# A change to a kernel

A Trainium2 kernel in raw Bass. Each change is traced through the code before it is run; then its result is given, and at the end why.

## The inputs

From the reference program:

~~~python
D_MODEL = 1024
BATCH = 1
SEQ = 512
DEPTH = 2
DN_HEADS = 4
DN_DK = 128
DN_DV = 128
DN_CONV = 4
DN_CHUNK = 64
DN_WIDTH = DN_HEADS * DN_DV
POOL_WINDOWS = (2, 4, 8, 16)
POOL_GROUP = 128
POOL_WIDTH = POOL_GROUP * len(POOL_WINDOWS)
SA_HEADS = 4
SA_HEAD_DIM = 128
SA_WIDTH = SA_HEADS * SA_HEAD_DIM
IDX_HEADS = 4
IDX_DIM = 64
TOPK_MAX = 256
Q_BLOCK = 128
ROPE_THETA = 10000.0
NORM_EPS = 1e-6
N_BRANCH = 3
BRANCH_WIDTH = 512
SPLIT_SIZES = (DN_WIDTH, DN_WIDTH, DN_WIDTH, DN_WIDTH, DN_HEADS, DN_HEADS,
               POOL_WIDTH, POOL_WIDTH,
               SA_WIDTH, SA_WIDTH, SA_WIDTH, SA_WIDTH, IDX_HEADS * IDX_DIM, IDX_DIM, IDX_HEADS,
               N_BRANCH * D_MODEL)
IN_WIDTH = sum(SPLIT_SIZES)
DEPTH_2 = 1
N_HEADS = 8
N_KV = 2
HEAD_DIM = 64
HPG = N_HEADS // N_KV
NSA_WIDTH = N_HEADS * HEAD_DIM
KV_WIDTH = N_KV * HEAD_DIM
ROPE_DIM = HEAD_DIM // 4
ROPE_THETA_2 = 500000.0
CMP_BLOCK = 32
CMP_STRIDE = 16
SLC_BLOCK = 64
N_SLC = 16
WINDOW = 512
def setup_inputs(seed=0):
    out = dict(first_inputs(seed))
    for name, value in second_inputs(seed + 1).items():
        if name != "x":
            out[name + "_2"] = value
    return out
def setup_inputs(seed=0):
    import zlib
    import numpy as np
    out = dict(_drawn_inputs(seed))
    spreads = {}
    factors = {'gate_b': 8.0,
     'dn_onorm': 5.524,
     'q_norm': 8.0,
     'k_norm': 8.0,
     'norm1_w_2': 8.0,
     'q_norm_w_2': 8.0,
     'k_norm_w_2': 21.816,
     'phi_k_pos_2': 64.0,
     'phi_v_pos_2': 194.68,
     'conv_b_2': 11.097,
     'lru_ba_2': 64.0,
     'lru_bx_2': 47.536,
     'norm2_w_2': 19.763}
    for name, (base, spread) in spreads.items():
        noise = np.random.default_rng([zlib.crc32(name.encode()), seed]).standard_normal(out[name].shape)
        drawn = base * np.exp(spread * noise) if base else spread * noise
        out[name] = jnp.asarray(drawn.astype(out[name].dtype))
    for name, factor in factors.items():
        out[name] = (out[name] * factor).astype(out[name].dtype)
    return out
~~~

## The kernel

This version passes the check below. Parts that the changes do not touch are left out, as marked.

~~~python
import math
from contextlib import ExitStack
import numpy as np
import concourse.bass as bass
from concourse import mybir
F32 = mybir.dt.float32
F32R = mybir.dt.float32r
ACT = mybir.ActivationFunctionType
ALU = mybir.AluOpType
AXX = mybir.AxisListType.X
T = 512
D = 1024
# ... lines 13 to 16 left out
U = 1024
# ... lines 18 to 101 left out
        elif kind in ("gq", "oq", "q2q", "o2q", "f1q"):
# ... lines 103 to 130 left out
        self.at, self.parts, self.n = {}, [], 0
# ... lines 132 to 134 left out
        self.at[name] = (self.n, self.n + a.shape[1])
# ... lines 136 to 139 left out
def rope_np(seq, dim, theta):
    inv = theta ** (-np.arange(0, dim, 2, dtype=np.float32) / np.float32(dim))
# ... lines 142 to 173 left out
def tables_b():
    c = Packed()
    inv = np.float32(500000.0) ** (-np.arange(8, dtype=np.float32) / np.float32(8))
# ... lines 177 to 192 left out
    at, n = {}, 0
# ... lines 194 to 201 left out
        at[name] = (n, n + k)
        n += k
    return at, n
def pack_columns(I):
    at, n = column_names()
# ... lines 207 to 234 left out
    put("lam", chunks(I["lru_lambda_2"][0]))
# ... lines 236 to 239 left out
    def then_inc(self, sem, n=1):
        return self
NOTHING = Nothing()
SHARED = {
    "pe_heads": "dn_mm tp gl h_g h_kk dn_up on_up qk_up h_w h_kv h_r h_uw sc_w sc_s sc_o on_mm",
    "pe_rows": "norm_mm qk_mm q2_mm k2_mm pl_mm lru_mm",
    "pe_attend": "sel_mm sp_s sp_t sp_o ns_s ns_t ns_o cm_s cm_t",
    "pe_compress": "ph_mm c_tr c_out ck_mm",
    "pe_tiles": "vtok vtok2 br nup",
    "act_small": "small_a lam_a f_sqa",
    "act_heads": "dn_hi on_hi dn_sq dn_r on_sq on_r egl gexp h_eg h_dt h_vb h_xt",
    "act_rows": "pl_p qk_sq qk_r qk_hi q2_sq q2_r k2_sq k2_r conv_0 conv2_0 conv_th zc_a pl_a ga_a gelu_a rec_a",
# ... lines 252 to 259 stand in the diff
    "dve_compress": "cz cg ck_n kcr",
    "dve_sums": "acc acc2 f_sq f_t",
}
SEM_OF = {step: name for name, steps in SHARED.items() for step in steps.split()}
class Counts:
# ... lines 265 to 279 left out
    def sig(self, name, *key, by=1):
        s = self.sem(name)
        if not name.startswith("free"):
            of = SEM_OF.get(name, name)
            self.n[of] = self.n.get(of, 0) + by
            if self.counting:
                assert (name, key) not in self.value, (name, key)
                self.value[(name, key)] = self.n[of]
        if self.counting:
            assert (name, key) not in self.used, (name, key)
            self.used.add((name, key))
        assert (name, key) in self.value, (name, key)
        return s, by
    def dma(self, name, *key):
        return self.sig(name, *key, by=16)
    def at(self, name, *key):
        return (None, 0) if self.counting else (self.sem(name), self.value[(name, key)])
    def nth(self, name, n):
        return (None, 0) if self.counting else (self.sem(name), n)
# ... lines 299 to 304 left out
    def wait_ge(self, sem, value):
        if self.e is not None and self.passed.get(sem.name, 0) < value:
            self.passed[sem.name] = value
            self.e.wait_ge(sem, value)
    def dma(self, out, in_):
        return NOTHING if self.e is None else self.e.dma_start(out, in_)
class Vec(Lane):
    def tt(self, out, a, b, op):
        return NOTHING if self.e is None else self.e.tensor_tensor(out, a, b, op)
    def ts(self, out, a, s1, op0, s2=None, op1=None):
        if self.e is None:
            return NOTHING
        if s2 is None:
            return self.e.tensor_scalar(out, a, s1, None, op0)
        return self.e.tensor_scalar(out, a, s1, s2, op0, op1)
    def stt(self, out, a, s, b, op0, op1):
        return NOTHING if self.e is None else self.e.scalar_tensor_tensor(out=out, in0=a, scalar=s, in1=b, op0=op0, op1=op1)
    def cp(self, out, a):
        return NOTHING if self.e is None else self.e.tensor_copy(out, a)
# ... lines 324 to 338 left out
    both = False
    def act(self, out, a, func, scale=1.0, bias=None, acc=None):
        if self.e is None:
            return NOTHING
        if func == ACT.Ln and not self.both:
            self.e.preload_act_table_set("natural_log_exp_and_others")
        if func in (ACT.Ln, ACT.Tanh):
            self.both = func == ACT.Ln
        kw = {}
        if bias is not None:
            kw["bias"] = bias
        if acc is not None:
            kw["accum_out"] = acc
        return self.e.activation(out, a, func, scale=scale, **kw)
    def cp(self, out, a):
        return NOTHING if self.e is None else self.e.activation(out, a, ACT.Copy)
    def tables(self):
        self.both = True
# ... lines 357 to 360 left out
        return NOTHING if self.e is None else self.e.matmul(out, lhsT, rhs, start=start, stop=stop, skip_group_check=share)
# ... lines 362 to 409 left out
def build(nc, units, consts, tabA, tabB, cols, poolw, lruw, phi1, phi2, x_in, x_out, cpack, apack, bpack):
# ... lines 411 to 420 left out
    sig, dma, at, nth = bk.sig, bk.dma, bk.at, bk.nth
    def done(*key):
        return at("unit", place[key])
# ... lines 424 to 481 left out
    def f2_bank(d, i):
        return ((0, 1, 2), (6, 7, 3))[d][(0, 1, 0, 2, 0, 1, 0)[i]]
# ... lines 484 to 490 left out
    banks = [ctx.enter_context(nc.psum_tensor(f"bank{i}", [128, 512], F32)) for i in range(8)]
    cst = sb("cst", [128, n_cst])
    identr = sb("identr", [128, 128], F32R)
    spreadr = sb("spreadr", [128, 5], F32R)
    sb("gaps", [128, 120])
    col = sb("col", [128, cols.shape[1]])
    colx = sb("colx", [128, 96])
# ... lines 498 to 521 left out
        L = Tiles()
# ... lines 523 to 525 left out
        L.yA = sb(f"yA{l}", [128, 4, T], stack=lay)
        L.bias3 = sb(f"bias{l}", [128, 256 + 384 + 512], stack=lay)
        L.wi = sb(f"wi{l}", [128, 4, 4], stack=lay)
        L.qi, L.ki = sb(f"qi{l}", [128, 2, T], stack=dn), sb(f"ki{l}", [128, T], stack=dn)
        L.rw = sb(f"rw{l}", [128, T], stack=dn)
        L.tpc = sb(f"tpc{l}", [128, 2, 4, 4], stack=dn)
        L.gcol = sb(f"gcol{l}", [128, 2, 4, 4], stack=dn)
        L.egl = sb(f"egl{l}", [128, 4, 4], stack=dn)
        L.qf, L.kf, L.vf = [sb(f"{n}f{l}", [128, 4, T], stack=dn) for n in "qkv"]
        L.hb2 = sb(f"hb{l}", [128, 24], stack=dn)
        L.aT = sb(f"aT{l}", [128, 4, 4, 128], stack=dtmp)
        L.lT = sb(f"lT{l}", [128, 4, 4, 128], stack=dtmp)
        L.kd = L.lT
        L.ik, L.iks = [L.lT[:, c, :, :].rearrange("p a b -> p (a b)") for c in range(2)]
        L.X0 = sb(f"X0{l}", [128, 4, 4, 128], stack=dtmp)
        L.vn, L.Sx = L.X0[:, 0, :, :], [L.X0[:, 1 + i, :, :] for i in range(2)]
        L.XT0 = sb(f"XT0{l}", [128, 4, 4, 128], stack=dtmp)
        L.Y = [sb(f"Y{e}{l}", [128, T], stack=dtmp) for e in range(2)]
        L.ER = sb(f"ER{l}", [128, 4, T], stack=dtmp)
        L.E, L.R = [L.ER[:, e, :] for e in range(2)], [L.ER[:, 2 + e, :] for e in range(2)]
        kv = sb(f"kv{l}", [128, 4, T], stack=dtmp)
        L.kb, L.vb = [kv[:, e, :] for e in range(2)], [kv[:, 2 + e, :] for e in range(2)]
        L.M, L.inv = kv[:, 0:2, :].rearrange("p a (j i) -> p (a j) i", i=32), kv[:, 2:4, :]
        L.X, L.XT = L.inv[:, 0, :].rearrange("p (i c) -> p i c", c=16), L.inv[:, 1, :].rearrange("p (c i) -> p c i", i=32)
        L.aa4 = L.E + L.R
        L.aa4k = [L.aT[:, c, :, :].rearrange("p a b -> p (a b)") for c in range(4)]
        L.m8s = sb(f"m8s{l}", [128, 8], stack=dtmp)
        L.scs = sb(f"scs{l}", [128, T], stack=dtmp)
        L.cdiag = sb(f"cdiag{l}", [128, 128], stack=dtmp)
        L.mix = [sb(f"mix{f}{l}", [128, T], F32R, stack=dtmp) for f in range(2)]
        L.gx = sb(f"gx{l}", [128, T], F32R, stack=dtmp)
        L.rmix = [L.gx, sb(f"rmix{l}", [128, T], F32R, stack=dtmp)]
# ... lines 558 to 561 left out
        L.rwr = sb(f"rwr{l}", [128, T], F32R, stack=dr)
        sb(f"dr_small{l}", [128, 80], stack=dr)
        sb(f"dr_q{l}", [128, 4, T], stack=dr)
        L.kfr, L.vfr = [sb(f"{n}fr{l}", [128, 4, T], F32R, stack=dr) for n in "kv"]
        sb(f"dr_heads{l}", [128, 24 + 13 * 1024 + 8 + 640], stack=dr)
        L.sq = [nacc, nr] + [sb(f"rsq{i}{l}", [128, T], stack=dr) for i in range(2)]
        dr.close()
        lr = ExitStack()
        L.Lxr = [sb(f"Lxr{l}{i}", [128, T], F32R, stack=lr) for i in range(3)]
        lr.close()
        L.Lx = [sb(f"Lx{l}{i}", [128, T], stack=p3) for i in range(3)]
        L.qs, L.ks = [sb(f"{n}{l}", [128, 4, T], stack=p3) for n in ("qs", "ks")]
        sb(f"gapa{l}", [128, 80], stack=p3)
        L.acc = sb(f"acc{l}", [128, 8, T], stack=p3)
        L.cdg = sb(f"cdg{l}", [128, 128], stack=p3)
        L.pw = sb(f"pw{l}", [128, 4, 128], stack=p3)
        L.m8 = sb(f"m8{l}", [128, 16], stack=p3)
        L.st2 = sb(f"stat{l}", [128, 8], stack=p3)
        L.gt = [sb(f"gt{l}0", [128, T], stack=p3)]
        sb(f"gapy{l}", [128, 104], stack=p3)
        L.yh, L.yl = [sb(f"{n}{l}", [128, 4, T], F32R, stack=p3) for n in ("yh", "yl")]
        L.vs, L.zc = [sb(f"{n}{l}", [128, 4, T], stack=p3) for n in ("vs", "zc")]
        L.Px = sb(f"Px{l}", [128, 5 * 384], stack=p3)
# ... lines 585 to 587 left out
        L.mh, L.ml = [sb(f"{n}{l}", [128, 8, T], F32R, stack=p4) for n in ("mh", "ml")]
# ... lines 589 to 597 left out
    gs = sb("gs", [128, 4, 24], stack=b2)
# ... lines 599 to 635 left out
    xt2 = sb("xt_2", [128, 8, T])
# ... lines 637 to 643 left out
    xts["A"], xts["B"] = xts[1], xt2
# ... lines 645 to 647 left out
    def C(name):
        a, b = cpack.at[name]
        return cst[:, a:b]
# ... lines 651 to 656 left out
    def K(name, i=0, rows=slice(0, 128)):
        return col[rows, names[name][0] + i:names[name][0] + i + 1]
    ident, ones, mean, blk, eps = C("ident"), C("ones"), C("mean"), C("blk"), C("eps")
    lc = colx[:, 8:48]
# ... lines 661 to 667 stand in the diff
    norm_of = {"in": "norm0", 0: "norm1", "A": "nrmA", "B": "nrmB"}
    feeds = {"in": "n0", 0: "n1", "A": "nA", "B": "nB"}
    blocks4 = [(h, b) for h in range(4) for b in range(4)]
# ... lines 671 to 674 left out
    G2 = [slice(0, 64), slice(64, 128)]
    quads = {"in": ("gq", 0), 0: ("gq", 1), "A": ("q2q",), "B": ("f1q",)}
    turn_of = {"in": 4, 0: 1, "A": 1, "B": 1}
    def quad_done(b, *key):
        return done(*key, 3) if b == 3 else at("quad", *key, b)
    def pass_done(k, *key):
        return done(*key, k // 2) if k % 2 else at("pass", *key, k)
# ... lines 682 to 702 left out
    def tensor_program(e):
# ... lines 704 to 711 left out
        def bank(b, *key):
            if held[b]:
                pe.wait_ge(*at(f"free{b}", *held[b]))
            held[b] = key
            bk.turn(f"free{b}", *key)
            return banks[b][:]
# ... lines 718 to 833 left out
        def delta(l):
# ... lines 835 to 873 left out
            def head(h, e):
# ... lines 875 to 877 left out
                pe.wait_ge(*at("h_n", l))
# ... lines 879 to 902 left out
                for i in range(4):
                    pe.mm(o[:, sq4(i)], L.R[e][:, sq4(i)], L.vb[e][:, sq4(i)], True, True)
                    t = pe.mm(o6[:, sq4(i)], L.kb[e][:, sq4(i)], L.R[e][:, sq4(i)], True, True)
                t.then_inc(*sig("h_uw", l, h))
                yield
            def state(n):
                ob = banks[5 + n % 2][:]
                for h in range(4):
                    pe.wait_ge(*at("h_qg", l, h))
                    t = pe.mm(ob[:, sq4(h)], L.Sx[(n - 1) % 2][:, h, :], L.qf[:, h, sq4(n)], False, True, share=True)
# ... lines 913 to 915 left out
            for n in range(4):
                if n > 0:
                    o = bank(4, "vn", l, n)
# ... lines 919 to 924 stand in the diff
                        state(n - 1)
                yield
                pe.wait_ge(*(at("free4", "vn", l, n) if n > 0 else at("vn0", l)))
# ... lines 928 to 933 stand in the diff
                for h in range(4):
                    t = pe.mm(ob[:, sq4(h)], L.vn[:, h, :], L.aT[:, h, n, :], h == 0, n == 0, share=True)
                if n == 0:
# ... lines 937 to 940 left out
        def select(l):
            L = layer[l]
            for b in range(1, 4):
                nk = 128 * (b + 1)
                yield from idle(SELECT[b - 1])
                for p in range(2):
                    pe.wait_ge(*at("ki", l))
                    pe.wait_ge(*at("qi", l, p))
                    for e in range(2):
                        r = slice(64 * e, 64 * e + 64)
                        t = pe.mm(bank(2 + e, "sel", l, b, 2 * p + e)[:, 0:nk], L.qi[r, p, sq4(b)], L.ki[r, 0:nk], True, True)
# ... lines 952 to 955 left out
        def front3(l):
            L, g = layer[l], f"n{l}"
            for j in range(4):
                n = take("v", l, j)
                for b in range(4):
# ... lines 961 to 968 left out
                    if j == 3 and b < 3:
                        t.then_inc(*sig("vtok", l, b))
# ... lines 971 to 1234 left out
        def merge3():
            for mp in range(4):
                n = take("nup", mp)
                for j in range(2):
                    m = 2 * mp + j
                    o = bank(4 + m % 4, "nu", m)
                    for k in range(4):
                        pe.wait_ge(*at("yl2", k))
                        t = prod3(o, n, slice(512 * j + 128 * k, 512 * j + 128 * k + 128), yh2[:, k, :], yl2[:, k, :], k == 0, k == 3)
                    t.then_inc(*(sig("nup", m) if j == 0 else sig("unit", n)))
        def second(q, d, i):
            n = take("f2", q, d, i)
            b, op = f2_bank(d, i), ("O1", "V1", "N2", "O2", "T3", "O3", "T4")[i]
            if i in (0, 1, 3):
                bank(b, "f2", q, d, {0: 6, 1: 5, 3: 3}[i])
            else:
                pe.wait_ge(*at("f2_part", q, d, {2: 0, 4: 2, 5: 1, 6: 4}[i]))
            for p in range(2):
                o = banks[b][:, 256 * p:256 * p + 256]
                for k in range(4):
                    pe.wait_ge(*at("fl", q, k, {"O3": "O2", "N2": "T3"}.get(op, op)))
                    xh, xl = f_at(op, k)
                    w = slice(512 * p + 128 * k, 512 * p + 128 * k + 128)
                    pe.mm(o, high_of(n)[:, w], xh, i in (0, 1, 3) and p == k == 0, False, True)
                    pe.mm(o, high_of(n)[:, w], xl, False, False, True)
                    t = pe.mm(o, low_of(n)[:, w], xh, False, k == 3, True)
            t.then_inc(*sig("unit", n))
        def ffn():
            for key in keys[FF:]:
                if key[0] == "f1":
                    for _ in tile(key, hidden_bank(*key[1:]), key, "nB"):
                        pass
# ... lines 1267 to 1289 left out
    def scalar_program(e):
        ac = Act(e)
# ... lines 1292 to 1322 left out
        def norm(w):
            key, g = quads[w], feeds[w]
            rooted, split_k = False, 0
            for j in range(5):
# ... lines 1327 to 1330 left out
                if not rooted and 2 * j >= turn_of[w]:
                    ac.wait_ge(*at("norm_mm", w))
                    ac.act(nr[:], banks[7][:], ACT.Ln, 1.0, eps).then_inc(*sig("free7", "norm", w))
                    ac.wait_ge(*at("free7", "norm", w))
                    ac.act(banks[7][:], nr[:], ACT.Exp, -0.5).then_inc(*sig("nrb", w))
                    ac.act(nr[:], nr[:], ACT.Exp, -0.5).then_inc(*sig("nr", w))
# ... lines 1337 to 1346 left out
        def gate(l, j):
            n, m, g, b = (1, 0, 2)[j // 8], j % 8, gate_at(j), gate_bank(j)
            bias = layer[l].hb2[:, 8 * n + m:8 * n + m + 1]
            if j < 4:
                ac.wait_ge(*at(f"free{j}", "gate", l, j))
                ac.act(tmp[g][:], tmp[g][:], ACT.Tanh, 0.5, bias).then_inc(*sig("gate0", l, j))
            else:
                ac.act(tmp[g][:], banks[b][:], ACT.Tanh, 0.5, bias).then_inc(*sig(f"free{b}", "gate", l, j))
        def front1(l):
# ... lines 1356 to 1360 left out
            for c in range(12):
                b = 4 + (c + 1) % 4
                cv, th = conv_tiles(c)
                ac.wait_ge(*done("p", l, 128 * c))
# ... lines 1365 to 1367 left out
                else:
                    ac.wait_ge(*at("conv_v", l, c - 2, 4))
                ac.act(cv[:], banks[b][:], ACT.Identity, K(f"conv{l}", 4 * c + 3), 0.0).then_inc(*sig("conv_0", l, c))
# ... lines 1371 to 1377 stand in the diff
                ac.act(th[:], cv[:], ACT.Tanh, 0.5).then_inc(*sig("conv_th", l, c))
                if c >= 4:
                    f, h = c // 4 - 1, c % 4
                    ac.wait_ge(*at("conv_v", l, c - 4, 4))
                    ac.act((L.aa4, L.aa4k)[f][h][:], (L.qf, L.kf)[f][:, h, :], ACT.Square, 0.5).then_inc(*sig("dn_sq", l, f, h))
        def proj(l):
            def index_q(c):
# ... lines 1385 to 1387 left out
                ac.wait_ge(*done("p", l, 5128 + 128 * c))
                ac.cp(x[:], banks[c][:]).then_inc(*sig(f"free{c}", "iq", l, c))
                yield
            def row(c):
                L, b, f, x = layer[l], row_bank(c), c // 4, row_tiles(c)[0]
                ac.wait_ge(*done("p", l, 3080 + 128 * c))
# ... lines 1394 to 1413 left out
            def gate_of(j):
                ac.wait_ge(*done(*gate_key(l, j)))
# ... lines 1416 to 1427 left out
        def delta(l):
            L, aa4 = layer[l], layer[l].aa4
            ac.wait_ge(*at("hb2", l))
            yield
            for f in range(2):
                ac.wait_ge(*at("dn_mm", l, f))
                rnorm(aa4[f][:], banks[4 + f][:], 4 + f, ("dn", l, f), "dn_r", l, f)
                ac.wait_ge(*at("dn_r", l, f))
# ... lines 1436 to 1446 stand in the diff
            ac.act(L.egl[:].rearrange("p b c -> p (b c)"), banks[5][:, 0:16], ACT.Exp).then_inc(*sig("egl", l))
            ac.wait_ge(*at("free5", "gl", l))
            ac.act(L.gcol[:, 1, :, :], L.gcol[:, 1, :, :], ACT.Exp).then_inc(*sig("gexp", l, 0))
            ac.act(L.gcol[:, 0, :, :], L.tpc[:, 0, :, :], ACT.Exp).then_inc(*sig("gexp", l, 1))
            yield
            for n in range(5):
                if n < 4:
# ... lines 1454 to 1457 left out
                    ac.act(L.Y[e][:], banks[4 + e][:], ACT.Exp).then_inc(*sig("h_eg", l, n))
                    ac.wait_ge(*at(f"free{4 + e}", "G", l, n))
                    ac.act(L.E[e][:], L.E[e][:], ACT.Exp).then_inc(*sig("h_dt", l, n))
                yield
            yield from idle(INVERSE - BACK + 6)
            ac.wait_ge(*at("inv", l, 31))
            ac.cp(L.XT, L.X.rearrange("p i c -> p c i")).then_inc(*sig("h_xt", l))
            ac.wait_ge(*at("h_xt", l))
            for f in range(2):
                ac.dma(invt_d[:, :, f, :].rearrange("n q c -> (n q) c"), L.inv[64 * f:64 * f + 64, 1, :]).then_inc(*dma("inverses_t", l, f))
# ... lines 1468 to 1475 left out
            def head(h, e):
# ... lines 1477 to 1480 left out
                ac.cp(L.Y[e][:], banks[s][:]).then_inc(*sig(f"free{s}", "W", l, h))
# ... lines 1482 to 1812 left out
        def merge3():
            for m in range(8):
                if m % 2 == 0:
                    take("nup", m // 2)
                ac.wait_ge(*done("c2", 3352 + 128 * 7))
                ac.wait_ge(*at("acc2", m))
                halve("mB", hh, acc2, m)
        def ffn():
            for n, part, jobs, at_edge in slots():
                for q, t in jobs:
                    if q > 0 or t >= 4:
                        x = 8 * q + t - 4
                        ac.wait_ge(*done("f1", q, t))
# ... lines 1826 to 1831 left out
                for q, t in jobs:
                    k, r, s = t // 2, tmp[t % 4], f_scratch(q, t // 2)
                    ac.wait_ge(*(done("f2", q - 1, 1, 6) if q > 0 else done("f1q", 3)))
# ... lines 1835 to 1846 left out
                if part is not None and part[0] == 3:
                    _, d, i = part
                    if i == 4:
                        ac.wait_ge(*at("f2_part", 3, d, 4))
                        ac.dma(x_out[:, 4 * d + 2:4 * d + 4, 256:512], xt2[:, 4 * d + 2:4 * d + 4, 256:512]).then_inc(*dma("out", d, i))
                    elif i == 5:
                        ac.wait_ge(*at(f"free{f2_bank(d, 3)}", "f2", 3, d, 3))
                        ac.wait_ge(*at(f"free{f2_bank(d, 5)}", "f2", 3, d, 5))
                        ac.dma(x_out[:, 4 * d:4 * d + 2, :], xt2[:, 4 * d:4 * d + 2, :]).then_inc(*dma("out", d, i))
                    elif i == 6:
                        ac.wait_ge(*at(f"free{f2_bank(d, 6)}", "f2", 3, d, 6))
                        ac.dma(x_out[:, 4 * d + 2:4 * d + 4, 0:256], xt2[:, 4 * d + 2:4 * d + 4, 0:256]).then_inc(*dma("out", d, i))
            ac.wait_ge(*nth("out", 16 * 6))
        ac.tables()
        half = U // 2
        ac.wait_ge(*at("first0"))
        ac.cp(wh[0][:, 0:half], stage[0][:, 0:half]).then_inc(*sig("hi_first"))
        ac.wait_ge(*at("norm_col"))
        for k in range(8):
            ac.wait_ge(*at(f"x{k - k % 2 if k > 1 else k}", "in"))
            raw_high("in", k)
            if k == 0:
                ac.wait_ge(*at("first1"))
                ac.cp(wh[0][:, half:U], stage[0][:, half:U]).then_inc(*sig("hi", 0))
# ... lines 1871 to 1878 left out
        for l in range(2):
# ... lines 1880 to 1883 left out
            ac.wait_ge(*done("br", l, 0, 3))
            ac.wait_ge(*at("free7", "C", l, 3))
# ... lines 1886 to 1889 left out
        lam = col[:, names["lam"][0]:names["lam"][1]]
        ac.act(lc[:, 0:8], lam, ACT.Abs).then_inc(*sig("lam_a", 0))
        ac.wait_ge(*at("lam_a", 0))
        ac.act(lc[:, 0:8], lc[:, 0:8], ACT.Exp, -1.0).then_inc(*sig("lam_a", 1))
        ac.wait_ge(*at("lam_a", 1))
        ac.act(lc[:, 0:8], lc[:, 0:8], ACT.Ln, 1.0, 1.0).then_inc(*sig("lam_a", 2))
# ... lines 1896 to 1904 left out
    def vector_program(e):
        dv = Vec(e)
# ... lines 1907 to 1916 left out
        def raw_low(w, k):
            dv.wait_ge(*at("xh", w, k))
            dv.stt(raw[w][1][:, k, :], xts[w][:, k, :], K(norm_of[w], k), raw[w][0][:, k, :].bitcast(F32), ALU.mult, ALU.subtract).then_inc(*sig("xl", w, k))
        def norm(w):
            x, g = xts[w], feeds[w]
            dv.wait_ge(*at("nrb", w))
            for k in range(9):
                if k < 8:
# ... lines 1925 to 1927 left out
                    dv.stt(tmp[k % 4][:], x[:, k, :], K(norm_of[w], k), banks[7][:], ALU.mult, ALU.mult).then_inc(*sig("hb", w, k))
# ... lines 1929 to 1931 left out
        def halve(g, low, high, acc, m):
            dv.wait_ge(*at("hh", g, m))
            dv.stt(low[:, m, :], acc[:, m, :], 0.5, high[:, m, :].bitcast(F32), ALU.mult, ALU.subtract).then_inc(*sig("hl", g, m))
# ... lines 1935 to 1946 left out
        def front1(l):
            L = layer[l]
            a, b = names[f"gateb{l}"]
            dv.ts(L.hb2[:], col[:, a:b], 0.5, ALU.mult).then_inc(*sig("hb2", l))
# ... lines 1951 to 1953 left out
                dv.tt(tmp[3 - j][:], banks[j][:], nr[:], ALU.mult).then_inc(*sig(f"free{j}", "gate", l, j))
            dv.set(L.rw[:], 0.0).then_inc(*sig("rw0", l))
            def small(c):
# ... lines 1957 to 1965 stand in the diff
                    index(L.ki[:], L.ik, L.iks, at("swapik", l, 4), "ki", l)
            for c in range(12):
                b = 4 + (c + 1) % 4
                cv, th = conv_tiles(c)
                dv.wait_ge(*at("conv_0", l, c))
                for i in range(1, 4):
                    if i > 1:
                        dv.wait_ge(*at("conv_v", l, c, i - 1))
                    t = dv.stt(cv[:, i:T], banks[b][:, 0:T - i], K(f"conv{l}", 4 * c + 3 - i), cv[:, i:T], ALU.mult, ALU.add)
# ... lines 1975 to 1977 left out
                dv.stt((L.qf, L.kf, L.vf)[c // 4][:, c % 4, :], th[:], 1.0, cv[:], ALU.add, ALU.mult).then_inc(*sig("conv_v", l, c, 4))
        def proj(l):
# ... lines 1980 to 1988 left out
            def row(c):
# ... lines 1990 to 1994 left out
                dv.stt(x[:], x[:], K(f"{w}n{l}"), TA("cosA"), ALU.mult, ALU.mult).then_inc(*sig("qk_n", l, c, 0))
                dv.stt(xs, xs, K(f"{w}swap{l}"), TA("sinA"), ALU.mult, ALU.mult).then_inc(*sig("qk_n", l, c, 1))
# ... lines 1997 to 2008 left out
        def mixed(mix, x, name, *key):
            dv.wait_ge(*at(f"{name}_hi", *key))
            dv.stt(mix[:], mix[:].bitcast(F32), C("later"), x[:], ALU.mult, ALU.subtract).then_inc(*sig(f"{name}_mix", *key))
        def delta(l):
# ... lines 2013 to 2016 left out
            for f in range(2):
# ... lines 2018 to 2021 left out
                for c in range(4):
                    x = (L.qf, L.kf)[f][:, c, :]
                    dv.stt(x, x, 0.5 * (1.0 if f else 128.0 ** -0.5), banks[4 + c][:], ALU.mult, ALU.mult).then_inc(*sig(f"free{4 + c}", "dn_row", l, f, c))
                if f == 0:
                    z1, z2 = L.Y
# ... lines 2027 to 2032 stand in the diff
                    dv.wait_ge(*at("small_v", l, 3))
                    dv.scan(L.rw[R1, :], C("reset")[R1, :], z1[R1, :], 0.0).then_inc(*sig("small_v", l, 4))
                    dv.wait_ge(*at("small_v", l, 4))
# ... lines 2036 to 2055 stand in the diff
                    s, E = 4 + n % 2, f4(L.E[n % 2][:])
                    dv.wait_ge(*at("h_eg", l, n))
# ... lines 2058 to 2072 stand in the diff
            prod, eye = L.E[0][:], L.inv[:, 0, :]
            dv.set(eye, 0.0).then_inc(*sig("inv", l, "zero"))
            dv.wait_ge(*at("inv", l, "zero"))
            dv.set(eye[0:64, 0:256:17], 1.0)
            dv.set(eye[64:128, 256:512:17], 1.0).then_inc(*sig("inv", l, 0))
# ... lines 2078 to 2080 left out
            for q in range(4):
                r = slice(32 * q, 32 * q + 32)
                t = dv.set(L.lT[r, :, :, r], 0.0)
            t.then_inc(*sig("h_n", l))
            dv.wait_ge(*at("blocks_in", l, 1))
            for j in range(31):
                n, w = 31 - j, min(j + 1, 16)
                p = prod[:, 0:n * w].rearrange("p (i c) -> p i c", c=w)
                dv.wait_ge(*at("inv", l, j))
                dv.tt(p, L.M[:, j, j + 1:32].unsqueeze(2).broadcast_to([128, n, w]), L.X[:, j, 0:w].unsqueeze(1).broadcast_to([128, n, w]), ALU.mult).then_inc(*sig("inv", l, "p", j))
                dv.wait_ge(*at("inv", l, "p", j))
                dv.tt(L.X[:, j + 1:32, 0:w], L.X[:, j + 1:32, 0:w], p, ALU.subtract).then_inc(*sig("inv", l, j + 1))
# ... lines 2093 to 2095 left out
            yield from idle(BACK)
            def head(h, e):
                s = 4 + e
                def column(j):
# ... lines 2100 to 2106 stand in the diff
                dv.tt(L.kd[:, h, :, :], f4(banks[6][:]), column(1), ALU.mult).then_inc(*sig("free6", "kt", l, h))
                yield
                for n in range(3):
                    dv.wait_ge(*at("h_r", l, h, n))
                    w = (128, 64, 32)[n]
                    part = lambda ap: ap[0:w, :, 128 - w:128]
                    dv.tt(part(f4(L.R[e][:])), part(L.XT0[:, h, :, :]), part(f4(banks[s][:])), ALU.subtract).then_inc(*sig(f"free{s}", "R", l, h, n))
# ... lines 2114 to 2117 left out
            u4 = L.vf[:].rearrange("p h (b d) -> p h b d", b=4)
            dv.ts(colx[:, 1:2], K(f"onorm{l}"), -0.25, ALU.mult).then_inc(*sig("hn", l))
            for n in range(4):
                if n == 0:
# ... lines 2122 to 2127 stand in the diff
                yield
                if n == 0:
                    dv.wait_ge(*at("sc_s", l, n))
                    dv.cp(L.Sx[0], f4(banks[7][:])).then_inc(*sig("free7", "S", l, n))
                elif n < 3:
# ... lines 2133 to 2135 left out
                    dv.tt(S, L.Sx[(n - 1) % 2], L.egl[:, n, :].unsqueeze(2).broadcast_to([128, 4, 128]), ALU.mult).then_inc(*sig("sc_e", l, n))
                    dv.wait_ge(*at("sc_s", l, n))
                    dv.wait_ge(*at("sc_e", l, n))
                    dv.tt(S, S, f4(banks[7][:]), ALU.add).then_inc(*sig("free7", "S", l, n))
                yield
        def select(l):
            L = layer[l]
            m8, sc = L.m8s[:], L.scs
            for b in range(1, 4):
# ... lines 2145 to 2147 left out
                for h in range(4):
                    o = banks[2 + h % 2][:, 0:nk]
                    dv.wait_ge(*at("sel_r", l, b, h))
                    if h == 0:
                        dv.wait_ge(*at("free4", "tp", l))
                        if b > 1:
                            dv.wait_ge(*at("sel", l, b - 1))
                        dv.ts(s, o, L.wi[:, b, 0:1], ALU.mult).then_inc(*sig("free2", "sel", l, b, h))
                    else:
                        dv.wait_ge(*at(f"free{3 - h % 2}", "sel", l, b, h - 1))
                        dv.stt(s, o, L.wi[:, b, h:h + 1], s, ALU.mult, ALU.add).then_inc(*sig(f"free{2 + h % 2}", "sel", l, b, h))
# ... lines 2159 to 2432 left out
        def nsa():
# ... lines 2434 to 2486 left out
            for c in range(4):
                dv.wait_ge(*at("yh2", c))
                dv.tt(yl2[:, c, :], onT[:, c, :], yh2[:, c, :].bitcast(F32), ALU.subtract).then_inc(*sig("yl2", c))
            yield
        def merge3():
            for m in range(8):
                b, g = 4 + m % 4, kept_tiles[m]
                dv.wait_ge(*at(f"free{m % 2}", "kept", m))
                dv.wait_ge(*(at("nup", m) if m % 2 == 0 else done("nup", m // 2)))
                dv.stt(g[:], g[:], 1.0, banks[b][:], ALU.add, ALU.mult).then_inc(*sig(f"free{b}", "nu", m))
# ... lines 2497 to 2500 left out
                    halve("mB", hl, hh, acc2, m - 1)
            halve("mB", hl, hh, acc2, 7)
        def combine(q, d, i):
            b = f2_bank(d, i)
            m, c = (4 * d, 4 * d + 2)[i in (1, 4, 6)], (0, 256)[i in (1, 2, 4, 5)]
            x = xt2[:, m:m + 2, c:c + 256]
            dv.wait_ge(*done("f2", q, d, i))
            if i in (3, 4, 5):
                dv.wait_ge(*at("f2_part", q, d, {3: 0, 4: 1, 5: 2}[i]))
            elif q > 0:
                j = {0: 3, 1: 4, 2: 5, 6: 6}[i]
                dv.wait_ge(*(at("f2_part", q - 1, d, 4) if j == 4 else at(f"free{f2_bank(d, j)}", "f2", q - 1, d, j)))
            op = ALU.subtract if i in (1, 4, 6) else ALU.add
            dv.tt(x, x, banks[b][:].rearrange("p (a b) -> p a b", a=2), op).then_inc(
                *(sig(f"free{b}", "f2", q, d, i) if i in (3, 5, 6) else sig("f2_part", q, d, i)))
        def weight_sum(n):
            if n >= n_units or keys[n][0] != "f2" or keys[n][3] not in (1, 2, 4, 5):
                return
            _, q, d, i = keys[n]
            of = lambda a: load_of["f2", q, d, a]
            p = (q, 0) if d else (q - 1, 1)
            if i == 1:
                if q + d > 0:
                    dv.wait_ge(*at("lod", place["f2", *p, 5]))
# ... lines 2525 to 2527 left out
            elif i == 2:
                dv.wait_ge(*landed(of("11")))
                dv.wait_ge(*at("w_sum", q, d, 1))
                if q + d > 0:
                    dv.wait_ge(*at("lod", place["f2", *p, 2]))
# ... lines 2533 to 2536 left out
            else:
                dv.wait_ge(*landed(of("12")))
                dv.wait_ge(*at("w_sum", q, d, 2))
                dv.wait_ge(*at("lod", place["f2", q, d, 1]))
                dv.tt(ws[0][:], ws[1][:], stage_of(of("12"))[:], ALU.add).then_inc(*sig("w_sum", q, d, 5))
        def weight_low(n):
            if n < n_units and by_dve(n):
                dv.wait_ge(*at("hi", n))
                dv.tt(low_of(n)[:], whole_of(n)[:], high_of(n)[:].bitcast(F32), ALU.subtract).then_inc(*sig("lod", n))
        def hidden(q, t):
            k, r, s = t // 2, tmp[t % 4], f_scratch(q, t // 2)
            b = hidden_bank(q, t)
            if q == 0 and t < 4:
                dv.wait_ge(*low("nB", 4 + t))
                dv.wait_ge(*quad_done(t, "f1q"))
                dv.stt(r[:], banks[t][:], 0.0, nr[:], ALU.max, ALU.mult).then_inc(*sig(f"free{t}", "f1", 0, t))
# ... lines 2553 to 2621 left out
        lam = col[:, names["lam"][0]:names["lam"][1]]
# ... lines 2623 to 2649 left out
    def pool_program(e):
# ... lines 2651 to 2716 left out
        half = U // 2
# ... lines 2718 to 2740 left out
    def sync_program(e):
# ... lines 2742 to 2876 left out
        half = U // 2
# ... lines 2878 to 2994 left out
~~~

## The check

Each version is built for the chip and then run in the instruction-level simulator with its race detector on. The run must end, and the outputs must be finite and agree with the reference within bounds. A version can fail by a data race, a semaphore race, a deadlock, NaN or inf, wrong values, a read of memory that it has not written, or a refusal by the build. The simulator fills memory that was never written with NaN and refuses most reads of bytes that still belong to an earlier tile. The race detector takes semaphore waits and drains, with what follows from them, as order. Queue order serves between TensorE's matmuls and transposes, except in the row-tile case below; on another engine it does not order a compute instruction's write after an earlier compute instruction's read, whatever the distance. It also counts as data races, when nothing orders them, two engines on one PSUM bank and 32-partition quadrant, reads included; two matmuls from different row tiles of one tiling mode into one bank and quadrant; and two Pool instructions in which different Q7 cores both read or both write the same 16 partitions, the cores being counted from each operand's start partition. A wait on an engine's compute instruction covers its earlier compute instructions. Most reads of SBUF or PSUM bytes last written under another tensor's name are refused, padding included.

## Change 1, to the kernel above

~~~diff
--- before.py
+++ after.py
@@ -252,8 +252,8 @@
     "act_attend": "sel_r sp_e ns_e cm_e gs_a",
     "act_compress": "cg_a ck_sq ck_r",
     "pool_zero": "vcz0 sC0",
-    "dve_small": "spreadr colx identr pick rw0 hb2 small_v hn gcol lam kz0 gs",
-    "dve_heads": "dn_mix g_hi g_mix h_e h_n h_k vn0 sc_e inv",
+    "dve_small": "spreadr colx identr pick rw0 hb2 small_v hn lam kz0 gs",
+    "dve_heads": "dn_mix g_hi g_mix h_gb h_n h_k vn0 sc_e inv",
     "dve_rows": "qi ki qk_n qk_o qk_mix q2_n q2r k2_n k2r rope conv_v conv2 gelu rec_v",
     "dve_attend": "top sel sp_r sp_n ns_r ns_n cm_v cm_n",
     "dve_pool": "pl_v pl_m pl_u pl_z yAg",
@@ -661,7 +661,7 @@
     f4 = lambda ap: ap.rearrange("p (a b) -> p a b", a=4)
     wide = lambda ap: ap.unsqueeze(1).broadcast_to([128, 4, 128])
     sq4 = lambda i: slice(128 * i, 128 * i + 128)
-    R0, R1 = slice(0, 4), slice(32, 40)
+    R0, R1, R2 = slice(0, 4), slice(32, 40), slice(0, 40)
     Q4 = [slice(32 * q, 32 * q + 32) for q in range(4)]
     order = [8 * n + m for n in (1, 0, 2) for m in range(8)]
     bias_at = (0, 0, 256, 640)
@@ -919,6 +919,9 @@
                     pe.wait_ge(*at("free6", "w", l, 3))
                     pe.wait_ge(*at("free7", "S", l, n - 1))
                     for h in range(4):
+                        if n == 1 and h == 2:
+                            t.then_inc(*sig("sc_w", l, n, "half"))
+                            o = bank(6, "vn", l)
                         t = pe.mm(o[:, sq4(h)], L.kf[:, h, sq4(n)], L.Sx[(n - 1) % 2][:, h, :], True, True)
                     t.then_inc(*sig("sc_w", l, n))
                     if n > 1:
@@ -928,6 +931,8 @@
                 if n < 3:
                     Sb = bank(7, "S", l, n)
                     for h in range(4):
+                        if n == 1 and h == 2:
+                            pe.wait_ge(*at("free6", "vn", l))
                         t = pe.mm(Sb[:, sq4(h)], L.kd[:, h, n, :], L.vn[:, h, :], True, True)
                     t.then_inc(*sig("sc_s", l, n))
                 ob = bank(5 + n % 2, "yA", l, n)
@@ -1371,7 +1376,6 @@
                 if c == 0:
                     ac.wait_ge(*done("small", l))
                     ac.cp(L.ik[64:128, :], banks[4][64:128, :]).then_inc(*sig("ik", l))
-                    ac.act(L.scs[R0, :], banks[4][R0, :], ACT.Tanh, 0.5).then_inc(*sig("small_a", l, 0))
                 if c < 11:
                     take("p", l, 128 * (c + 1))
                 ac.wait_ge(*at(f"free{b}", "conv", l, c))
@@ -1436,11 +1440,11 @@
                 ac.cp(L.mix[f][:], aa4[f][:]).then_inc(*sig("dn_hi", l, f))
             z1, z2 = L.Y
             ac.wait_ge(*at("small_v", l, 1))
-            ac.act(z2[R1, :], z1[R1, :], ACT.Abs).then_inc(*sig("small_a", l, 1))
+            ac.act(z2[R2, :], z1[R2, :], ACT.Abs).then_inc(*sig("small_a", l, 1))
             ac.wait_ge(*at("small_a", l, 1))
-            ac.act(z2[R1, :], z2[R1, :], ACT.Exp, -1.0).then_inc(*sig("small_a", l, 2))
+            ac.act(z2[R2, :], z2[R2, :], ACT.Exp, -1.0).then_inc(*sig("small_a", l, 2))
             ac.wait_ge(*at("small_a", l, 2))
-            ac.act(z2[R1, :], z2[R1, :], ACT.Ln, 1.0, 1.0).then_inc(*sig("small_a", l, 3))
+            ac.act(z2[R2, :], z2[R2, :], ACT.Ln, 1.0, 1.0).then_inc(*sig("small_a", l, 3))
             ac.act(colx[R1, 0:1], K(f"alog{l}", 0, R1), ACT.Exp).then_inc(*sig("small_a", l, 4))
             yield from idle(6)
             ac.wait_ge(*at("gl", l))
@@ -1957,9 +1961,8 @@
                 if c == 0:
                     dv.wait_ge(*done("small", l))
                     dv.wait_ge(*at("rw0", l))
+                    dv.cp(L.Y[0][0:32, :], banks[4][0:32, :])
                     dv.ts(L.Y[0][R1, :], banks[4][R1, :], K(f"dt{l}", 0, R1), ALU.add).then_inc(*sig("small_v", l, 1))
-                    dv.wait_ge(*at("small_a", l, 0))
-                    dv.ts(L.rw[R0, :], L.scs[R0, :], 1.0, ALU.add, 0.5, ALU.mult).then_inc(*sig("small_v", l, 0))
                     dv.ts(L.rw[64:72, :], banks[4][0:8, :], 1.0 / 16.0, ALU.mult).then_inc(*sig("free4", "small", l))
                 if c == 5:
                     dv.wait_ge(*at("tab", "A"))
@@ -2027,6 +2030,7 @@
                     dv.wait_ge(*at("small_a", l, 3))
                     dv.wait_ge(*at("small_v", l, 1))
                     dv.stt(z1[R1, :], z1[R1, :], 0.0, z2[R1, :], ALU.max, ALU.add).then_inc(*sig("small_v", l, 2))
+                    dv.stt(L.rw[R0, :], z1[R0, :], 0.0, z2[R0, :], ALU.min, ALU.subtract)
                     dv.wait_ge(*at("small_a", l, 4))
                     dv.wait_ge(*at("small_v", l, 2))
                     dv.ts(z1[R1, :], z1[R1, :], colx[R1, 0:1], ALU.mult, -1.0, ALU.mult).then_inc(*sig("small_v", l, 3))
@@ -2036,20 +2040,20 @@
                     dv.cp(L.gx[R1, :], L.rw[R1, :]).then_inc(*sig("g_hi", l))
                     dv.wait_ge(*at("g_hi", l))
                     dv.stt(L.gx[R1, :], L.gx[R1, :].bitcast(F32), C("second")[R1, :], L.rw[R1, :], ALU.mult, ALU.subtract).then_inc(*sig("g_mix", l))
-            gc, beta = L.tpc[:, 0, :, :], L.tpc[:, 1, :, :]
+            gc, gb = L.tpc[:, 0, :, :], L.tpc[:, 1, :, :]
             bv = f4(banks[4][:])
             dv.wait_ge(*at("tp", l))
             dv.cp(gc, bv[:, :, 32:36])
-            dv.cp(beta, bv[:, :, 0:4])
+            dv.cp(gb, bv[:, :, 0:4])
             dv.cp(L.wi[:], bv[:, :, 68:72]).then_inc(*sig("free4", "tp", l))
             yield
             yield
             yield
+            dv.wait_ge(*at("free4", "tp", l))
+            dv.tt(gb, gc, gb, ALU.subtract).then_inc(*sig("h_gb", l))
+            dv.wait_ge(*at("h_gb", l))
             dv.wait_ge(*at("egl", l))
-            dv.wait_ge(*at("free4", "tp", l))
-            dv.tt(L.gcol[:, 1, :, :], f4(banks[5][:, 0:16]), gc, ALU.subtract).then_inc(*sig("free5", "gl", l))
-            dv.wait_ge(*at("gexp", l, 1))
-            dv.tt(L.gcol[:, 1, :, :], L.gcol[:, 1, :, :], beta, ALU.mult).then_inc(*sig("gcol", l))
+            dv.tt(L.gcol[:, 1, :, :], f4(banks[5][:, 0:16]), gb, ALU.subtract).then_inc(*sig("free5", "gl", l))
             yield
             for n in range(5):
                 if n < 4:
@@ -2058,15 +2062,13 @@
                     if n > 1:
                         dv.wait_ge(*at("free7", "l", l, n - 2))
                     for i in range(4):
-                        t = dv.stt(E[:, i, :], banks[s][:, sq4(i)], gc[:, i, n:n + 1], C("decay"), ALU.subtract, ALU.add)
+                        t = dv.stt(E[:, i, :], banks[s][:, sq4(i)], gb[:, i, n:n + 1], C("decay"), ALU.subtract, ALU.add)
                     t.then_inc(*sig(f"free{s}", "G", l, n))
                 if n > 0:
                     h = n - 1
                     E = f4(L.E[h % 2][:])
                     dv.wait_ge(*at("h_dt", l, h))
-                    dv.tt(E, E, beta[:, :, h:h + 1].broadcast_to([128, 4, 128]), ALU.mult).then_inc(*sig("h_e", l, h))
                     dv.wait_ge(*at("h_kk", l, h))
-                    dv.wait_ge(*at("h_e", l, h))
                     for out, b, free in ((L.aT, 6, "a"), (L.lT, 7, "l")):
                         dv.tt(out[:, h, :, :], f4(banks[b][:]), E, ALU.mult).then_inc(*sig(f"free{b}", free, l, h))
                 yield
@@ -2100,7 +2102,7 @@
                     return L.gcol[:, j, :, h:h + 1].broadcast_to([128, 4, 128])
                 yield
                 dv.wait_ge(*at("h_kv", l, h))
-                dv.wait_ge(*at("gcol", l))
+                dv.wait_ge(*at("gexp", l, 1))
                 if h > 1:
                     dv.wait_ge(*at("h_uw", l, h - 2))
                 dv.tt(f4(L.kb[e]), f4(banks[6][:]), column(0), ALU.mult)
@@ -2122,6 +2124,11 @@
                     dv.wait_ge(*at("free4", "u", l, 2))
                     dv.wait_ge(*at("free6", "w", l, 3))
                     dv.cp(L.vn, u4[:, :, n, :]).then_inc(*sig("vn0", l))
+                elif n == 1:
+                    dv.wait_ge(*at("sc_w", l, n, "half"))
+                    dv.tt(L.vn[:, 0:2, :], u4[:, 0:2, n, :], f4(banks[4][:])[:, 0:2, :], ALU.subtract).then_inc(*sig("free4", "vn", l, n))
+                    dv.wait_ge(*at("sc_w", l, n))
+                    dv.tt(L.vn[:, 2:4, :], u4[:, 2:4, n, :], f4(banks[6][:])[:, 2:4, :], ALU.subtract).then_inc(*sig("free6", "vn", l))
                 else:
                     dv.wait_ge(*at("sc_w", l, n))
                     dv.tt(L.vn, u4[:, :, n, :], f4(banks[4][:]), ALU.subtract).then_inc(*sig("free4", "vn", l, n))
~~~

### Trace

1. Diff, hunk by hunk.
- Names: `gcol` leaves `dve_small`; `h_e` becomes `h_gb` in `dve_heads`.
- `R2 = slice(0, 40)` is new.
- Tensor, n=1: heads 2 and 3 of `vn` go to bank 6 under `bank(6, "vn", l)`, with a new increment `sc_w(l,1,"half")`; the S matmuls wait on `free6 vn` before head 2.
- ACT front1: the Tanh of bank 4 rows 0:4 into `scs` and `small_a 0` go. ACT delta: Abs, Exp, Ln widen to rows 0:40 of Y.
- DVE front1: copies bank 4 rows 0:32 into Y[0]; the wait on `small_a 0` and signal `small_v 0` go.
- DVE delta: a new stt writes `rw[R0]`; `tpc[:,1]` becomes `gb`, rewritten as gc - gb; the E stt takes gb; the beta multiplies on E and gcol go; the head waits on `gexp 1`.
- DVE state loop: two half subtractions at n=1.

2. Is the mathematics the same? Before, beta = 0.5(1+tanh(b/2)) = sigmoid(b). Now z2 = ln(1+exp(-|b|)) and the row is min(b,0) - z2 = ln sigmoid(b). After the transpose, gb = gc - ln beta. E = bank - gb + decay, so its exponential is the old one times beta of the same partition, block i and head n; the old multiply used `beta[:, :, h:h+1]`, the same element. gcol[:,1] = exp(last - gc + ln beta), equal to the old product. gcol[:,0] still reads `tpc[:,0]`, which is not rewritten. ln beta is never positive, so no exponent grows. The values agree.

3. Are the inputs of the wider rows written? `dv.cp(L.Y[0][0:32, :], ...)` fills rows 0:31 and the following ts rows 32:39, which signals `small_v 1`; ACT waits on it, and that covers the copy. Rows 0:39 are therefore all written under the name Y. Bank 4 rows 8:31 belong to a unit whose output reaches rows 64:128, so one 128-row product writes them. Their weights are in left-out packing lines; what ACT leaves for them in z2 is read by nobody. The start partition is 0, and ACT writes z2 rows 0:39 before DVE reads z2[R0] behind `small_a 3`.

4. Is `rw[R0]` ordered? DVE waited on `rw0` in front1. The new stt carries no signal, but `small_v 3` and `small_v 4` follow it on DVE, and the transpose also needs the scanned rows behind `small_v 4`. A wait there covers it. The tensor wait itself is left out; so is any use of the removed key `small_v 0`.

5. What did the wait on `small_a 0` also protect? ACT runs `ac.cp(L.ik[64:128, :], banks[4][64:128, :])` and then ran the Tanh. DVE waited for that Tanh, hence for the ik copy as well, before its `free4 small`. Now DVE releases bank 4 after `done small`, `rw0` and its own reads, with nothing from ACT that covers the ik copy. Conv bank 4+(c+1)%4: c=0 gives 5, c=1 gives 6, c=2 gives 7, c=3 gives 4. So unit p 384 is the first conv writer of bank 4, and `free4` no longer proves that ik was read.

6. Does another edge close this? ACT executes `take("p", l, 128 * (c + 1))` after the ik copy at c=0, then again at c=1 and c=2. The shown ACT code produces high weights (`hi`), and the tensor unit must have them. If the take for 128, 256 or 384 produces the high part of unit 384, its signal comes after the ik copy and orders the overwrite. Only a lookahead of three or more units would place it before. The body of `take` and the number of `wh` buffers are left out, so this is not settled by a printed line. The placement of the take for c+1 right after `done p c` fits a short lookahead. It stays the main exposure.

7. Bank conflicts in front1 besides that: DVE reads quadrants 0 and 1, while ACT reads only quadrants 2 and 3. The former ACT read of quadrant 0 is gone. No overlap.

8. gb and gcol. The three copies end in `free4 tp`; DVE waits on it, subtracts in place and waits on `h_gb` before both the gcol subtraction and the E stt. `egl` is still awaited before DVE reads bank 5, so ACT and DVE do not share it at once. ACT waits on `free5 gl` before exponentiating gcol[:,1] and reading tpc[:,0]. The head waits on `gexp 1`, which comes after `gexp 0` on ACT, so both columns are complete.

9. E at h. ACT writes E and signals `h_dt`; DVE waits on it and on `h_kk`, then multiplies into aT and lT. With the intermediate write gone, `h_e` has nothing to order in these lines. E is rewritten at n only after `free7 l n-2`, the last reader. For n=2 that is head 0, for n=3 head 1; n=4 writes none.

10. State at n=1. The tensor engine takes bank 4, waits on `free6 w 3`, runs heads 0 and 1, puts `half` on head 1's matmul, takes bank 6 (held by w 3, already awaited), runs heads 2 and 3 at columns 256:512 and signals `sc_w(l,1)`. DVE after `half` reads bank 4 columns 0:256 while the tensor engine writes bank 6: different banks. After the full signal it reads bank 6 columns 256:512. Shapes are [128,2,128] on all operands, with one PSUM input each.

11. Is vn safe? Its n=0 readers precede head 1's matmul in tensor order, and matmuls complete in program order per the Trainium skill's TensorE page, so `half` covers them. S at n=1 reads heads 0 and 1 after `free4 vn 1`, heads 2 and 3 after `free6 vn`. The yA matmuls follow, and `bank(6, "yA", l, 1)` waits on `free6 vn` too. yA's head 0 uses start, which clears the bank's written-bits; later heads overwrite, and `state(1)` accumulates at n=2 as before. At n=2 and n=3 the old whole-bank path holds, with bank 4 taken after `free4 vn` of the previous n.

12. Counts and deadlock. `half` and the full key differ; both are counted in tensor order on one semaphore. `free6 vn` gets its turn between `w 3` and `yA 1`, and DVE increments it once per layer. DVE needs only the two `sc_w` values, both issued before the tensor wait on `free6 vn`: no cycle. Dropping one Tanh leaves the Ln table switch in place, since conv Tanh still clears `both`.

13. Weighing. The algebra, gb chain and bank 6 split close. The open place is the ik read of bank 4 against unit 384, now dependent on ACT's weight conversion instead of `free4`; if that edge were missing, a data race would come first. The riskiest new access in the printed code is the bank 6 half read, closed by `dv.wait_ge(*at("sc_w", l, n))`. With ACT's takes standing between ik and unit 384, the forecast is a pass, with a data race as the alternative.

Verdict before the run: it passes the check (chance of passing: 70 in 100).

### Result

The version passed the check. It also gave the right result on a Trainium2 chip.

## Why change 1 passed

A near version failed with a data race:

~~~text
PsumBankConflict: PSUM bank conflict (core 0): DVE READ(bank4) and the earlier PE WRITE(bank4) both use PSUM bank 4, partitions 0-31, and nothing orders them: the earlier instruction is PE instruction #1345 and engine DVE is only synchronized with PE instructions through #1343.
Prior Instruction I-2645 :  PE Matmult out=[dt.float32@bank4_set+384:[[512, 128], [1, 128]]] in=[dt.float32@X00_set+896:[[2048, 128], [1, 128]], dt.float32@kf0_set+1664:[[2048, 128], [1, 128]]] start_tensor_calc=True stop_tensor_calc=True tile_size=(128, 128) tile_position=(0, 0)  update:S[s_pe_heads]++1
[cut]
~~~

From that version to this one (the hunks that bear on the fault; 5 others are left out):

~~~diff
--- before.py
+++ after.py
@@ -920,20 +920,18 @@
                     pe.wait_ge(*at("free7", "S", l, n - 1))
                     for h in range(4):
+                        if n == 1 and h == 2:
+                            t.then_inc(*sig("sc_w", l, n, "half"))
+                            o = bank(6, "vn", l)
                         t = pe.mm(o[:, sq4(h)], L.kf[:, h, sq4(n)], L.Sx[(n - 1) % 2][:, h, :], True, True)
-                        if n == 1 and h == 1:
-                            t.then_inc(*sig("sc_w", l, n, "half"))
                     t.then_inc(*sig("sc_w", l, n))
                     if n > 1:
                         state(n - 1)
                 yield
-                if n == 1:
-                    pe.wait_ge(*at("vnh", l))
-                else:
-                    pe.wait_ge(*(at("free4", "vn", l, n) if n > 0 else at("vn0", l)))
+                pe.wait_ge(*(at("free4", "vn", l, n) if n > 0 else at("vn0", l)))
                 if n < 3:
                     Sb = bank(7, "S", l, n)
                     for h in range(4):
                         if n == 1 and h == 2:
-                            pe.wait_ge(*at("free4", "vn", l, n))
+                            pe.wait_ge(*at("free6", "vn", l))
                         t = pe.mm(Sb[:, sq4(h)], L.kd[:, h, n, :], L.vn[:, h, :], True, True)
                     t.then_inc(*sig("sc_s", l, n))
@@ -2136,9 +2126,8 @@
                     dv.cp(L.vn, u4[:, :, n, :]).then_inc(*sig("vn0", l))
                 elif n == 1:
-                    vb4 = f4(banks[4][:])
                     dv.wait_ge(*at("sc_w", l, n, "half"))
-                    dv.tt(L.vn[:, 0:2, :], u4[:, 0:2, n, :], vb4[:, 0:2, :], ALU.subtract).then_inc(*sig("vnh", l))
+                    dv.tt(L.vn[:, 0:2, :], u4[:, 0:2, n, :], f4(banks[4][:])[:, 0:2, :], ALU.subtract).then_inc(*sig("free4", "vn", l, n))
                     dv.wait_ge(*at("sc_w", l, n))
-                    dv.tt(L.vn[:, 2:4, :], u4[:, 2:4, n, :], vb4[:, 2:4, :], ALU.subtract).then_inc(*sig("free4", "vn", l, n))
+                    dv.tt(L.vn[:, 2:4, :], u4[:, 2:4, n, :], f4(banks[6][:])[:, 2:4, :], ALU.subtract).then_inc(*sig("free6", "vn", l))
                 else:
                     dv.wait_ge(*at("sc_w", l, n))
~~~

The easiest place to break is the n=1 split of `vn`. DVE now starts on heads 0 and 1 after `dv.wait_ge(*at("sc_w", l, n, "half"))`, while the tensor engine still runs heads 2 and 3. In the code, `o = bank(6, "vn", l)` sends those two heads to another bank, and DVE reads bank 6 only after the full `sc_w`.

The near version left all four heads in bank 4 and sent `vnh` after reading `vb4[:, 0:2, :]`. Its message names the pair: a DVE read and PE #1345, writing at `bank4_set+384`. The operands fit layer 0, head 3, n=1: kf0 3·512+128 = 1664 and X0 512+3·128 = 896. DVE was synchronized only through #1343, which is head 1's matmul, two before head 3. The columns are disjoint (0:256 against 384:512), but the rule in the message and on the PSUM page goes by bank and 32-partition quadrant, not by address.

The bank 6 turn is ordered too: `pe.wait_ge(*at("free6", "w", l, 3))` precedes it, and `pe.wait_ge(*at("free6", "vn", l))` precedes the S matmul of head 2. The gate change holds because `gb` carries gc minus ln beta into both exponentials.

The trace in hindsight. The forecast was right. Step 10 decided it: different banks for the two halves, with bank 6 read after the full signal; steps 11 and 12 closed vn and the turns. Step 5 follows from the printed code; steps 6 and 13 rested on the left-out body of `take`. The pass settles for the simulator that some order stands between the `ik` copy of bank 4 and unit 384's writes; which edge gives it is not printed. Step 4's transpose wait was also left out, and the pass shows that it suffices there. The chip run gave the right result, which does not by itself prove the order.

To carry over. When a matmul group's completion is split so that another engine can read the first half early, check that the second half goes to a different PSUM bank, since disjoint columns of one bank and quadrant still conflict.
